# A change to a kernel

A Trainium2 kernel in raw Bass. Each change is traced through the code before it is run; then its result is given, and at the end why.

## The inputs

From the reference program:

~~~python
D_MODEL = 1024
BATCH = 1
SEQ = 512
DEPTH = 1
CHUNK = 64
Q_BLOCK = 128
MLA_HEADS = 8
MLA_NOPE = 64
MLA_ROPE = 32
MLA_QK = MLA_NOPE + MLA_ROPE
MLA_V = 64
Q_LORA = 256
KV_LORA = 128
ROPE_BASE = 10000.0
CA_HEADS = 8
CA_HEAD_DIM = 64
LEFT_CHUNKS = 8
BAND = (LEFT_CHUNKS + 1) * CHUNK
MAX_REL = 256
MLA_WIDTH = MLA_HEADS * MLA_V
CA_WIDTH = CA_HEADS * CA_HEAD_DIM
IN_WIDTHS = (Q_LORA, KV_LORA, MLA_ROPE, CA_WIDTH, CA_WIDTH, CA_WIDTH, D_MODEL, D_MODEL)
IN_WIDTH = Q_LORA + KV_LORA + MLA_ROPE + 3 * CA_WIDTH + 2 * D_MODEL
N_GROUPS = 4
EXPERTS_PER_GROUP = 8
N_EXPERTS = N_GROUPS * EXPERTS_PER_GROUP
TOP_K = 2
EXPERT_FF = 256
NORM_EPS = 1e-6
NEG_INF = -1e30
N_MOD = 6
D_MIX = 2 * D_MODEL
D_ATT = D_MIX // 2
ATT_HEAD_DIM = 64
ATT_HEADS = D_ATT // ATT_HEAD_DIM
ATT_STEPS = 128
DILATIONS = (1, 4, 16)
D_SSM = D_MIX - D_ATT
SSM_HEAD_DIM = 64
SSM_HEADS = D_SSM // SSM_HEAD_DIM
SSM_GROUPS = 2
SSM_STATE = 128
CONV_WIDTH = 4
CHUNK_2 = 128
NORM_EPS_2 = 1e-5
def setup_inputs(seed=0):
    out = dict(first_inputs(seed))
    for name, value in second_inputs(seed + 1).items():
        if name != "x":
            out[name + "_2"] = value
    return out
def setup_inputs(seed=0):
    import zlib
    import numpy as np
    out = dict(_drawn_inputs(seed))
    spreads = {}
    factors = {'g_mix': 3.245,
     'g_q': 8.0,
     'g_kv': 3.425,
     'b_re': 11.138,
     'conv_b_2': 3.549,
     'ln_b_2': 2.675,
     'b_rg': 5.2,
     'g_ffn': 2.872}
    for name, (base, spread) in spreads.items():
        noise = np.random.default_rng([zlib.crc32(name.encode()), seed]).standard_normal(out[name].shape)
        drawn = base * np.exp(spread * noise) if base else spread * noise
        out[name] = __import__('jax').numpy.asarray(drawn.astype(out[name].dtype))
    for name, factor in factors.items():
        out[name] = (out[name] * factor).astype(out[name].dtype)
    return out
~~~

## The kernel

This version passes the check below. Parts that the changes do not touch are left out, as marked.

~~~python
from contextlib import ExitStack
import numpy as np
import concourse.bass as bass
from concourse import mybir
F32 = mybir.dt.float32
F32R = mybir.dt.float32r
I32 = mybir.dt.int32
ALU = mybir.AluOpType
ACT = mybir.ActivationFunctionType
AX_X = mybir.AxisListType.X
P = 128
T = 512
TT = T // P
D = 1024
KT = D // P
RING = 8
# ... lines 17 to 20 left out
N_EXP, SLOTS = 32, 64
# ... lines 22 to 30 left out
OUT_ORDER = [(0, 0), (0, 1)] + [(i, s) for i in range(1, KT) for s in (1, 0)]
ALPHA = 2.0 ** 0.25
# ... lines 33 to 39 stand in the diff
V_NAMES = [("c", 8), ("b_ada", 48), ("g_mix", 8), ("g_ffn", 8), ("g_final", 8), ("g_q", 2), ("g_kv", 1),
           ("conv_w", 48), ("conv_b", 12), ("att_g", 8), ("ssm_g", 8), ("ln_g", 8), ("ln_b", 8),
# ... lines 42 to 53 left out
def build(nc, xT_d, vec_d, rows_d, pos_d, rel_d, wr_d, wdt_d, pre_d, moe_d, post_d, out_d):
    ctx = ExitStack()
    with ctx:
        def sb(name, shape, dt=F32):
            return ctx.enter_context(nc.sbuf_tensor(name, shape, dt))
        def sem(name):
            return ctx.enter_context(nc.semaphore(name))
# ... lines 61 to 64 left out
        ring, ring_r = region("ring", [P, PAIR_TILES, D])
        RA = sb("RA", [P, KT, T])
        RB, RBr = region("RB", [P, KT, T])
        RC, RCr = region("RC", [P, KT, T])
        RD, RDr = region("RD", [P, KT, T])
        RE, REr = region("RE", [P, KT, T])
        RF, RFr = region("RF", [P, KT, T])
        RG, RGr = region("RG", [P, KT, T])
        RH, RHr = region("RH", [P, KT, T])
        SB = sb("SB", [P, 2, T])
        PQ = sb("PQ", [P, 4, T])
        PB, SQ = PQ[:, 0:2, :], PQ[:, 2:4, :]
# ... lines 77 to 81 left out
        ones = sb("ones", [P, P])
# ... lines 83 to 85 left out
        small = sb("small", [P, 256])
# ... lines 87 to 92 left out
        ps = [ctx.enter_context(nc.psum_tensor(f"ps{i}", [P, T], F32)) for i in range(8)]
        ext_d = nc.dram_tensor("ext_scratch", [HG, 640], F32, kind="Internal").ap()
        exp_d = nc.dram_tensor("expert_rows", [ZERO_ROW + P, D], F32, kind="Internal").ap()
        mod = small[:, 8:56]
# ... lines 97 to 105 left out
        aneg = small[:, 120:136]
        tok_w = small[:, 144:152].rearrange("p (j t) -> p j t", j=2)
        tok_row = small[:, 152:160].bitcast(I32)
        slot_w = small[:, 160:162]
        strip_sum = small[:, 180:196]
# ... lines 111 to 117 stand in the diff
        def ada_mods(g, at):
            return at.rearrange("p (j b) -> p j b", b=4)
        def nmax(n, s):
            i = 140 + n % 2 * 2 + s
            return small[:, i:i + 1]
# ... lines 123 to 126 left out
            return tile[:, pair % 2 * 8:pair % 2 * 8 + 8]
        def probs(n):
# ... lines 129 to 134 stand in the diff
        cosT, sinT = PB[:, 0, :], PB[:, 1, :]
        qlT, kvT, krT = RH[:, 0:2, :], RH[:, 2, :], RH[:, 3, :]
        qnT, kvnT = RH[:, 4:6, :], RH[:, 6, :]
        qbT, kbT = RC[:, 0:4, :], RC[:, 4:8, :]
        vb, va = RF[:, 0:4, :], RF[:, 4:8, :]
# ... lines 140 to 184 left out
        w_ada = [sem(f"w_ada{n}") for n in range(3)]
# ... lines 186 to 199 left out
        w_late = [sem(f"w_late{n}") for n in range(RING - 4)]
        w_hi = sem("w_hi")
        w_split = sem("w_split")
        half_used = sem("half_used")
        ada_full = sem("ada_full")
        ada_ev = sem("ada_ev")
        ada_done = sem("ada_done")
        x_hi = sem("x_hi")
        x_lo = sem("x_lo")
        h_lo = sem("h_lo")
# ... lines 210 to 224 left out
        sq_ready = sem("sq_ready")
        sq_used = sem("sq_used")
# ... lines 227 to 229 left out
        acc = sem("acc")
        ev = [sem("ev0"), sem("ev1")]
# ... lines 232 to 268 left out
        ang_ok = sem("ang_ok")
        pos_in = sem("pos_in")
# ... lines 271 to 276 stand in the diff
        yd_full = sem("yd_full")
        yo_full = sem("yo_full")
# ... lines 279 to 301 left out
        mod_h = sem("mod_h")
# ... lines 303 to 310 left out
        def V(name, i=0, n=1):
            return vec[:, V_AT[name] + i:V_AT[name] + i + n]
        M_S1, M_G, M_O, M_Q2, M_XBC, M_Z, M_OUT = 0, 16, 40, 48, 72, 84, 100
        def home(m):
            return (m % 4) if m < M_Q2 else (m - M_Q2) % RING
        def part(m):
            return ring_r[:, RING + m % 4, :]
        def remainder(m):
            return ring_r[:, home(m), :]
        def pair_of(tile, k):
            return ring_r[:, tile:tile + 2, k * P:(k + 1) * P]
# ... lines 322 to 330 left out
        def arrival(m):
            if m < M_Q2:
                return w_in[m % 4], 16 * (m // 4 + 1), ring[:, home(m), :]
            n = m - M_Q2
            if n % RING < 4:
                return w_in[n % RING], 16 * (n // RING + 1 + M_Q2 // 4), ring[:, home(m), :]
            return w_late[n % RING - 4], 16 * (n // RING + 1), ring[:, home(m), :]
        def used(m):
            if M_V <= m < M_G:
                return acc, PE_V[(m - M_V) // 2] + 2
            if M_V2 <= m < M_XBC:
                return acc, PE_Q2 + 16 + (m - M_V2) // 2 * 2 + 2
            if M_Z <= m < M_OUT:
                return acc, z_tile(m - M_Z) + 1
            for first, e in ((M_XBC, PE_XBC), (M_Q2, PE_Q2), (M_O, PE_O)):
# ... lines 346 to 351 left out
        M_V, M_V2 = M_S1 + 12, M_Q2 + 16
# ... lines 353 to 381 left out
        def gu_done(p, n_over=0):
            return consumed(gu_at(p) + 3, n_over)
# ... lines 384 to 393 stand in the diff
            return w_ada[0], (16 if c == 0 else 32 * (c - 2))
        Z_BEHIND = 10
        PE_S1 = 0
        PE_U = PE_S1 + 14
        PE_V = (PE_S1 + 12, PE_U + 16)
        PE_OT = PE_V[1] + 2
        PE_O = PE_OT
        PE_H = PE_O + 8
        PE_Q2 = PE_H + 8
        PE_OT2 = PE_Q2 + 24
# ... lines 404 to 411 left out
        assert all(e % 2 == 0 for e in (PE_U, PE_OT, PE_O, PE_H, PE_Q2, PE_OT2, PE_XBC, PE_Z0, PE_YT, PE_ZB))
        def bank(e):
            if PE_XT <= e < PE_BT:
# ... lines 415 to 420 stand in the diff
                return PE_Z0
            return PE_ZA + i - 1 if i < Z_BEHIND else PE_ZB + i - Z_BEHIND
        def half(ap, h):
            return ap[(h % 2) * 64:(h % 2) * 64 + 64, h // 2, :]
        bias_hc = ring[:, 4:8, :].rearrange("p a (b c) -> p (a b) c", b=2)
# ... lines 426 to 441 left out
        ST_H1, ST_Q, ST_KV, ST_H2 = 0, 8, 10, 11
# ... lines 443 to 446 left out
        def _(sp):
            sp.dma_start(vec[:, :], vec_d).then_inc(c_in, 16)
            sp.dma_start(rows[:, :], rows_d.partition_broadcast(P)).then_inc(c_in, 16)
            def load_chunk(c):
# ... lines 451 to 458 stand in the diff
                    n = 17 + 3 * (2 * (c - 4) + b)
                    sp.dma_start(ring[:, 4 + 2 * b:6 + 2 * b, :],
                                 pre_d[n:n + 2].rearrange("t p d -> p t d")).then_inc(w_ada[0], 16)
            def load_tile(m):
# ... lines 463 to 476 stand in the diff
                if i % 2:
                    load_chunk(3 + i // 2)
            sp.wait_ge(ada_full, 10)
            sp.dma_start(ring[:, 4:7, :], pre_d[64:67].rearrange("t p d -> p t d")).then_inc(w_u, 16)
# ... lines 481 to 498 left out
            sp.wait_ge(acc, PE_O + 6)
            load_pair(4)
            load_pair(5)
            sp.wait_ge(acc, PE_O + KT)
            load_pair(6)
            load_pair(7)
            sp.wait_ge(ada_full, 12)
            load_pair(8)
            load_pair(9)
            sp.wait_ge(sq_used, ST_H2 + KT)
            load_pair(10)
            sp.wait_ge(acc, PE_H + 8)
# ... lines 511 to 516 left out
            with sp.Fori(0, n_over) as q:
                at = sp.value_load(units[0:1, 1, bass.ds(q, 1)], min_val=0, max_val=N_EXP - 1)
                for j in range(PAIR_LOADS):
                    if j % 2 == 0:
                        sp.wait_ge(moe_used, N_CUT + j // 2 + 1 - PASS + q * PASS)
                    sp.dma_start(moe_tile(j // 2)[:, j % 2 * D:j % 2 * D + D],
                                 moe_d[bass.ds(at * PAIR_LOADS + j, 1)].squeeze(0)).then_inc(w_moe[j // 2], 16)
# ... lines 524 to 529 left out
            for n in range(N_POST):
# ... lines 531 to 534 left out
                else:
                    sp.wait_ge(*used(M_Q2 + n - RING))
                sp.dma_start(ring[:, n % RING, :], post_d[stored_post(n)]).then_inc(arrival(M_Q2 + n)[0], 16)
            for k in range(KT):
                sp.wait_ge(fin_ok, k + 1)
                sp.dma_start(out_d[k * P:(k + 1) * P, :], RC[:, k, :]).then_inc(out_done, 16)
            sp.wait_ge(out_done, 16 * KT)
        @block.tensor
        def _(pe):
            mm = nc.tensor.matmul
            e_state = [0]
            def free_bank(e):
                assert e == e_state[0], (e, e_state[0])
                e_state[0] += 1
                if PE_Q2 + 4 <= e < PE_OT2:
                    pe.wait_ge(ev[e % 2], e // 2 - 1)
                elif PE_XT <= e < PE_BT:
                    if e >= PE_XT + 6:
                        b = e - PE_XT - 6
# ... lines 554 to 560 stand in the diff
                k_n = free or KT
                for k in range(k_n):
                    last = mm(bank(e)[:, :], w[:, k * P:(k + 1) * P], x(k), start=(k == 0), stop=(k == k_n - 1))
                last.then_inc(acc, 1)
            def split_tile(out, m, x, first=True, last=True, ready=None, n_k=KT):
                xh, xl = x
                pe.wait_ge(w_split, m + 1)
                for k in range(n_k):
                    if ready:
                        pe.wait_ge(*ready(k))
# ... lines 571 to 575 left out
            def split_column(e, m, x, ready=None):
                free_bank(e)
                split_tile(bank(e)[:, :], m, x, ready=ready).then_inc(acc, 1)
            def split_two(e, m, x, ready, between=None):
# ... lines 580 to 590 stand in the diff
                        last = mm(out, remainder(m + i)[:, w], xh(k), start=False, stop=(k == KT - 1))
                        if k == KT - 1:
                            last.then_inc(acc, 1)
                    if between:
                        between(k)
            def two(hi, lo):
                return (lambda k: hi[:, k, :]), (lambda k: lo[:, k, :])
            def split_pair_tok(e, m, x):
                xh, xl = x
                pe.wait_ge(w_split, m + 2)
                for t in range(TT):
# ... lines 602 to 610 left out
                    if t % 2:
                        last.then_inc(acc, 1)
            def stats(at, n, b, ks=None):
                for k in ks or range(n):
                    pe.wait_ge(sq_ready, at + k + 1)
                    mm(ps[b][:, :], ones[:, :], SQ[:, (at + k) % 2, :], start=(k == 0),
                       stop=(k == n - 1)).then_inc(sq_used, 1)
            def stats_summed(at, n, b):
                pe.wait_ge(sq_used, at + n - 2)
                mm(ps[b][:, :], ones[:, :], SQ[:, 1, :], start=True, stop=False).then_inc(sq_used, 1)
# ... lines 621 to 637 stand in the diff
                n = len(ADA_GROUPS[group])
                for m in range(4):
                    last = mm(ps[b][:, m * n:m * n + n], ada_rows[group][:, m * P:(m + 1) * P], strip_sum[:, 0:n],
                              start=True, stop=True)
                last.then_inc(ada_done, 1)
            def hT(k):
                return RB[:, k, :]
            def attend(groups):
# ... lines 646 to 648 left out
                def scores(n):
# ... lines 650 to 653 left out
                    if n in (2 * NPU, 2 * NPU + 1):
                        pe.wait_ge(ev[0], PE_OT2 // 2 + n % 2 - 1)
                        pe.wait_ge(ev[1], PE_OT2 // 2 + n % 2 - 1)
# ... lines 657 to 708 left out
                        spread(n // TT - 1)
                spread(last_n // TT - 1)
# ... lines 711 to 726 stand in the diff
                    stats(ST_Q, 2, 2)
# ... lines 728 to 734 stand in the diff
                    for i, (a, b) in enumerate(((0, 0), (0, 1), (1, 0))):
                        last = mm(bank(e)[:, :], w[a], x[b], start=(n == i == 0), stop=(n == len(pairs) - 1 and i == 2))
                last.then_inc(acc, 1)
# ... lines 738 to 760 left out
            for i in range(KT):
# ... lines 762 to 765 left out
                for s in range(2):
                    split_tile(ps[b + s][:, :], m + s, two(RBr, RGr)).then_inc(g_used, 1)
                pe.wait_ge(w_split, m + 3)
                for s in range(2):
                    for k in range(4 * s, 4 * s + 4):
# ... lines 771 to 776 left out
                        last = mm(out, remainder(m + 2)[:, w], REr[:, k, :], start=False, stop=(k % 4 == 3))
                last.then_inc(g_used, 1)
            pe.wait_ge(g_done, KT - 1)
            for i in range(KT):
                split_column(PE_O + i, M_O + i, two(RDr, RHr), ready=(lambda k: (g_done, k + 1)) if i == 0 else None)
# ... lines 782 to 788 stand in the diff
                pe.wait_ge(h_ok, k + 1)
                s = k % 2
# ... lines 791 to 796 left out
            for i in range(KT):
# ... lines 798 to 808 left out
                last.then_inc(acc, 1)
# ... lines 810 to 816 left out
            pe.wait_ge(ev[0], PE_Q2 // 2)
            pe.wait_ge(ev[1], PE_Q2 // 2)
# ... lines 819 to 830 left out
            def gate_up(p, at, unit, buf, gathered, q=0):
                for s in range(4):
                    pe.wait_ge(x_ev, gathered + s + 1)
                    pe.wait_ge(*moe_landed(at + s, q))
# ... lines 835 to 879 left out
            def down(p, at, q=0):
                pe.wait_ge(ht_ev, p + 1 + q)
                for f in range(2):
                    pe.wait_ge(*moe_landed(at + f, q))
# ... lines 884 to 1092 left out
            for i in range(KT):
# ... lines 1094 to 1097 left out
                for last in range(2):
# ... lines 1099 to 1104 left out
                    ready = None
                    if i == 0:
                        ready = (lambda k: (s_lo, k + 1)) if s else (lambda k: (x_lo, 16 + k + 1))
# ... lines 1108 to 1165 left out
        def _(act):
            A = nc.scalar.activation
            links = [0]
            def link(ins):
                links[0] += 1
                ins.then_inc(act_c, 1)
                act.wait_ge(act_c, links[0])
            def evict(e, what):
                pairs, scale = what
                act.wait_ge(acc, e + 1)
# ... lines 1176 to 1178 left out
            def norm(idx, at, n, b, src, ready, eps):
                for k in range(n):
                    ready(k)
                    if at + k >= 2:
                        act.wait_ge(sq_used, at + k - 1)
                    A(SQ[:, (at + k) % 2, :], src(k), ACT.Square).then_inc(sq_ready, 1)
                root(idx, at, n, b, eps)
            def square(at, k, src):
                act.wait_ge(sq_used, at + max(k - 1, 0))
                A(SQ[:, 0 if k else 1, :], src, ACT.Square).then_inc(sq_ready, 1)
            def root(idx, at, n, b, eps):
                act.wait_ge(sq_used, at + n)
# ... lines 1191 to 1194 left out
            def hi(m):
                s, count, tile = arrival(m)
                act.wait_ge(s, count)
                if m >= 4:
                    act.wait_ge(*used(m - 4))
                A(part(m), tile, ACT.Copy).then_inc(w_hi, 1)
            def attend(groups, before_last=None):
# ... lines 1202 to 1212 left out
                def evict_o(pair):
                    act.wait_ge(pv_done, TT * (pair + 1))
                    A(OT_DST[pair // PAIRS][:, pair % PAIRS, :], ps[6][:, :], ACT.Copy).then_inc(o_raw, 1)
                def evict_pt(n):
# ... lines 1217 to 1220 left out
                    A(turned_probs(n)[:, 1, 0:w], ps[5][:, 0:w], ACT.Copy).then_inc(pt_ready[1], 1)
# ... lines 1222 to 1237 left out
            act.wait_ge(c_in, 32)
            act.wait_ge(consts, 1)
# ... lines 1240 to 1246 stand in the diff
            hi(0)
# ... lines 1248 to 1261 stand in the diff
                    norm(1, ST_Q, 2, 2, lambda k: qlT[:, k, :], lambda k: None, eps1)
                if i == 9:
# ... lines 1264 to 1266 left out
            for k in range(3):
                A(RHr[:, k, :], RH[:, 4 + k, :], ACT.Copy).then_inc(u_hi, 1)
            act.wait_ge(w_u, 16)
            for j in range(2):
# ... lines 1271 to 1282 stand in the diff
            attend((0, 1))
            act.wait_ge(pt_full, 2 * NU)
            act.wait_ge(s_full, 2 * NU)
            for k in range(KT):
                act.wait_ge(o_ready, PAIRS + k + 1 if k < PAIRS else 2 * PAIRS)
                A(blocks(REr[:, k, :]), heads_out(k), ACT.Copy).then_inc(oab_hi, 1)
            for i in range(KT):
# ... lines 1290 to 1297 left out
                A(PB[:, i % 2, :], ps[b + 1][:, :], ACT.Tanh, scale=0.5).then_inc(g_tanh, 1)
# ... lines 1299 to 1310 left out
            for i in range(KT):
                e = PE_H + i
                t, feat = i // 2, slice(i % 2 * T, i % 2 * T + T)
                act.wait_ge(acc, e + 1)
                A(h2_hi[:, t, feat], bank(e)[:, :], ACT.Copy, scale=rinv_c[:, t:t + 1])
                A(h2_raw[:, t, feat], bank(e)[:, :], ACT.Copy, scale=rinv_c[:, t:t + 1]).then_inc(ev[i % 2], 1)
# ... lines 1317 to 1323 left out
            def turned_hidden(p, used_at, q=0):
# ... lines 1325 to 1327 left out
                A(hidT[:, p % 2, :, :], ps[2 + p % 2][:, 0:256].rearrange("p (f s) -> p f s", f=2),
                  ACT.Copy).then_inc(ht_ev, 1)
            def downs(p, used_at, q=0, rows=P):
# ... lines 1331 to 1333 left out
                A(Z[0:rows, p % 2, 0:T], ps[4][0:rows, :], ACT.Copy).then_inc(z_ev, 1)
                act.wait_ge(moe_used, used_at)
                A(Z[0:rows, p % 2, T:D], ps[5][0:rows, :], ACT.Copy).then_inc(z_ev, 1)
# ... lines 1337 to 1365 left out
            def weighted(t):
                act.wait_ge(g_in[t], 32)
                A(top_rows[0][:, t, :], top_rows[0][:, t, :], ACT.Copy, scale=tok_w[:, 0, t:t + 1]).then_inc(yw_ok, 1)
            def downs_split(p, used_at, q):
                u = p - last_p
                act.wait_ge(dn_half, p + 1 + q)
                A(late_z[:, u, 0, 0:T], ps[4][:, :], ACT.Copy, scale=slot_w[:, u:u + 1]).then_inc(late_hi, 1)
                act.wait_ge(moe_used, used_at)
                A(late_z[:, u, 0, T:D], ps[5][:, :], ACT.Copy, scale=slot_w[:, u:u + 1]).then_inc(late_hi, 1)
# ... lines 1375 to 1385 left out
            for k in range(KT):
                act.wait_ge(x1_ok, KT + k + 1)
                A(RBr[:, k, :], RA[:, k, :], ACT.Copy, scale=V("g_final", k)).then_inc(x_hi, 1)
                A(RC[:, k, :], RA[:, k, :], ACT.Square).then_inc(sq_ready, 1)
# ... lines 1390 to 1392 left out
            for i in range(24):
                if i < 22:
                    hi(M_Q2 + i + 4)
                if i >= 16:
                    act.wait_ge(col_ok, 1)
                    act.wait_ge(acc, PE_Q2 + i + 1)
# ... lines 1399 to 1417 left out
            for i in range(13):
                if i < 12:
                    hi(M_XBC + i + 2)
                    if i == 7:
                        act.wait_ge(heads_full, 1)
                        A(PTB[:, 0, :], ps[0][:, :], ACT.Copy).then_inc(heads_sb, 1)
                    if i == 10:
# ... lines 1425 to 1427 left out
                        A(tmp_t[:, :, :], tmp_t[:, :, :], ACT.Ln, bias=ones[:, 0:1]).then_inc(sp2, 1)
                    if i >= 2:
                        act.wait_ge(conv_ok, i - 1)
                    act.wait_ge(acc, PE_XBC + i + 1)
# ... lines 1432 to 1441 left out
            def gate_out(i):
# ... lines 1443 to 1445 left out
                act.wait_ge(acc, e + 1)
                A(zbuf(i), bank(e)[:, :], ACT.Silu).then_inc(ev[e % 2], 1)
            def gated(i):
# ... lines 1449 to 1451 left out
                else:
                    k = i - KT
                    square(ST_SS, k, RH[:, k, :])
                    A(RFr[:, k, :], RH[:, k, :], ACT.Copy, scale=V("ssm_g", k)).then_inc(s_hi, 1)
# ... lines 1456 to 1486 left out
            def mix_parts(dst, src, ks):
                for k in ks:
                    act.wait_ge(mixn, k + 1)
                    A(dst[:, k, :], src[:, k, :], ACT.Copy).then_inc(x_hi, 1)
# ... lines 1491 to 1505 left out
            for k in range(KT):
                act.wait_ge(cen_ok, k + 1)
                A(RB[:, k, :], RC[:, k, :], ACT.Square).then_inc(sq_ready, 1)
            act.wait_ge(d_ok, 1)
            A(SQ[:, 1, :], SQ[:, 0, :], ACT.Square).then_inc(sq_ready, 1)
            act.wait_ge(sq_used, ST_VAR + KT)
# ... lines 1512 to 1514 left out
            for k in range(KT):
                act.wait_ge(ln_ok, k + 1)
                A(RC[:, k, :], RC[:, k, :], ACT.Identity, bias=V("ln_b", k)).then_inc(fin_ok, 1)
        @block.vector
        def _(dve):
            v = nc.vector
            links = [0]
            def link(ins):
                links[0] += 1
                ins.then_inc(dve_c, 1)
                dve.wait_ge(dve_c, links[0])
            def evict(e, what):
                pairs, scale = what
                dve.wait_ge(acc, e + 1)
# ... lines 1529 to 1531 left out
            def lo(m):
                dve.wait_ge(w_hi, m + 1)
                v.tensor_tensor(remainder(m), arrival(m)[2], part(m).bitcast(F32), ALU.subtract).then_inc(w_split, 1)
            def sq_add(at, k):
# ... lines 1536 to 1542 stand in the diff
                def bias_max(n, s):
                    g, p, t = n // NPU, n % NPU // TT, T_ORDER[n % TT]
# ... lines 1545 to 1588 left out
            def angles(quarter, dst):
# ... lines 1590 to 1600 left out
                link(v.tensor_scalar(red, red, quarter * TWO_PI, 3.1415925, ALU.add, ALU.min))
                link(v.tensor_scalar(dst, red, -3.1415925, None, ALU.max))
# ... lines 1603 to 1636 stand in the diff
                    dve.wait_ge(ev[1], 2)
                    dve.wait_ge(zero_ok, 1)
                    link(v.tensor_scalar(sinT, sinT, V("sign"), None, ALU.mult))
# ... lines 1640 to 1654 left out
                if i == 10:
                    dve.wait_ge(rinv_ok, 3)
# ... lines 1657 to 1663 stand in the diff
                    v.tensor_tensor(RHr[:, 4 + k, :], RH[:, 4 + k, :], RHr[:, k, :].bitcast(F32), ALU.subtract).then_inc(u_split, 1)
                else:
                    high, low = u_parts(k - 3)
                    v.tensor_tensor(low, ring[:, 1 + k, :], high.bitcast(F32), ALU.subtract).then_inc(u_split, 1)
# ... lines 1668 to 1684 stand in the diff
                link(v.tensor_tensor(SB[:, 0, :], OTK[:, r, :], cosT, ALU.mult))
                link(v.tensor_tensor(SB[:, 1, :], PTB[:, r, :], sinT, ALU.mult))
                for h in range(4):
                    hh, o = 4 * r + h, 64 if h % 2 == 0 else 32
                    ins = v.tensor_tensor(RD[o:o + 32, hh, :], SB[32 * h:32 * h + 32, 0, :],
# ... lines 1690 to 1695 left out
            for k in range(KT):
# ... lines 1697 to 1699 left out
                v.tensor_tensor(blocks(RFr[:, k, :]), heads_out(k), blocks(REr[:, k, :].bitcast(F32)),
                                ALU.subtract).then_inc(oab_lo, 1)
            for i in range(KT):
# ... lines 1703 to 1713 left out
                v.tensor_tensor(RHr[:, i, :], SB[:, i % 2, :], RDr[:, i, :].bitcast(F32),
                                ALU.subtract).then_inc(g_done, 1)
            for i in range(KT):
# ... lines 1717 to 1721 left out
                dve.wait_ge(acc, e + 1)
                v.scalar_tensor_tensor(RA[:, i, :], bank(e)[:, :], gt1h[:, i:i + 1], RA[:, i, :], ALU.mult,
                                       ALU.add).then_inc(x1_ok, 1)
                dve.wait_ge(x1_ok, i + 1)
                dve.sem_inc(ev[e % 2], 1)
                if i == 0:
# ... lines 1728 to 1736 stand in the diff
            dve.wait_ge(lg_raw, 1)
            dve.wait_ge(rinv_ok, 4)
# ... lines 1739 to 1775 left out
            v.tensor_tensor(lane(16, 4), top2, top1, ALU.subtract).then_inc(sp1, 1)
# ... lines 1777 to 1787 left out
            for t in range(TT):
                dve.wait_ge(ev[0], PE_H // 2 + t + 1)
                dve.wait_ge(ev[1], PE_H // 2 + t + 1)
                v.tensor_tensor(h2_lo[:, t, :], h2_raw[:, t, :], h2_hi[:, t, :].bitcast(F32),
                                ALU.subtract).then_inc(h2t_ok, 1)
# ... lines 1793 to 1899 left out
            with dve.Fori(0, n_over) as q:
# ... lines 1901 to 1907 left out
                v.tensor_tensor(Xu, ps[GATHER_BANKS[0]][:, :].rearrange("p (k s) -> p k s", k=KT),
                                mod[:, 24:32].unsqueeze(2).to_broadcast([P, KT, SLOTS]), ALU.add).then_inc(x_ev, 1)
# ... lines 1910 to 1927 left out
            def late_rest(p, hf):
# ... lines 1929 to 1931 left out
                v.scalar_tensor_tensor(late_z[:, u, 1, x], ps[4 + hf][:, :], slot_w[:, u:u + 1],
                                       late_z[:, u, 0, x].bitcast(F32), ALU.mult, ALU.subtract).then_inc(z_ev, 1)
# ... lines 1934 to 1943 left out
            for k in range(KT + 1):
                if k < KT:
                    dve.wait_ge(yt_full, k + 1)
                    v.scalar_tensor_tensor(RA[:, k, :], ps[Y_BANKS[k]][:, :], mod[:, 40 + k:41 + k], RA[:, k, :], ALU.mult,
                                           ALU.add).then_inc(x1_ok, 1)
# ... lines 1949 to 1955 stand in the diff
            v.tensor_tensor(RC[:, 0:4, :], RC[:, 0:4, :], RC[:, 4:8, :], ALU.add).then_inc(sum_ok, 1)
            dve.wait_ge(sum_ok, 1)
            v.tensor_tensor(RC[:, 0:2, :], RC[:, 0:2, :], RC[:, 2:4, :], ALU.add).then_inc(sum_ok, 1)
            lo(M_Q2 + 2)
            lo(M_Q2 + 3)
            def scaled(i):
                dst, src, scale = q2_dst(i)
                dve.wait_ge(acc, PE_Q2 + i + 1)
# ... lines 1964 to 1985 left out
            for i in range(24):
# ... lines 1987 to 2005 left out
                if i >= 16:
                    k = i - 16
                    v.scalar_tensor_tensor(RA[:, k, :], RA[:, k, :], V("g_final", k), RINV[:, :], ALU.mult, ALU.mult)
            dve.wait_ge(ev[0], (PE_Q2 + 16) // 2)
            dve.wait_ge(ev[1], (PE_Q2 + 16) // 2)
# ... lines 2011 to 2017 stand in the diff
            dve.wait_ge(pv_done, 4 * NPU)
# ... lines 2019 to 2123 left out
            def state_rest(k):
                dve.wait_ge(s_hi, k + 1)
                v.scalar_tensor_tensor(RHr[:, k, :], RH[:, k, :], V("ssm_g", k), RFr[:, k, :].bitcast(F32), ALU.mult,
                                       ALU.subtract).then_inc(s_lo, 1)
# ... lines 2128 to 2132 left out
            for i in range(Z_BEHIND, 16):
                lo(M_Z + i + 2)
                if i < Z_BEHIND + 4:
                    for k in (2 * (i - Z_BEHIND), 2 * (i - Z_BEHIND) + 1):
                        v.scalar_tensor_tensor(RB[:, k, :], RB[:, k, :], V("att_g", k), RINV[:, :], ALU.mult,
                                               ALU.mult).then_inc(mixn, 1)
                if i == Z_BEHIND + 3:
                    dve.wait_ge(mixn, KT)
                    dve.sem_inc(rinv_used, 1)
# ... lines 2142 to 2148 stand in the diff
            gated(15)
            lo(M_OUT + 2)
            dve.wait_ge(rinv_ok, 7)
            def state_out(i):
                dve.wait_ge(*((acc, PE_OUT + 1) if i == 0 else (half_used, i + 1)))
# ... lines 2154 to 2158 left out
            for i in range(KT):
# ... lines 2160 to 2164 left out
                if 2 <= i < KT - 1:
# ... lines 2166 to 2168 left out
                    v.tensor_tensor(SQ[:, 1, :], first, RA[:, i - 1, :], ALU.add).then_inc(rsum_ok, 1)
# ... lines 2170 to 2175 left out
                dve.wait_ge(acc, e + 1)
                v.tensor_tensor(RA[:, i, :], RA[:, i, :], bank(e)[:, :], ALU.add).then_inc(r_ok, 1)
# ... lines 2178 to 2182 left out
            v.tensor_scalar(SQ[:, 0, :], ps[2][:, :], 1.0 / D, None, ALU.mult).then_inc(d_ok, 1)
            dve.wait_ge(d_ok, 1)
            def moved(k):
                v.tensor_tensor(RC[:, k, :], RC[:, k, :], SQ[:, 0, :], ALU.subtract).then_inc(d_ok, 1)
            moved(0)
            dve.wait_ge(sq_ready, ST_VAR + KT + 1)
            dve.wait_ge(sq_used, ST_VAR + KT - 1)
            v.scalar_tensor_tensor(SQ[:, 1, :], ps[5][:, :], 1.0 / D, SQ[:, 1, :], ALU.mult,
                                   ALU.subtract).then_inc(sq_used, 1)
# ... lines 2192 to 2201 left out
        def _(pool):
            g = nc.gpsimd
            links = [0]
            def link(ins):
                links[0] += 1
                ins.then_inc(pool_c, 1)
                pool.wait_ge(pool_c, links[0])
# ... lines 2209 to 2223 left out
            g.iota(iota64[:, :], [[1, SLOTS]], base=0, channel_multiplier=0, allow_small_or_imprecise_dtypes=True)
            pool.wait_ge(rev_in, 16)
# ... lines 2226 to 2236 stand in the diff
            link(g.memset(RD[0:32, 1:8:2, :], 0.0))
            pool.sem_inc(zero_ok, 1)
# ... lines 2239 to 2247 left out
            pool.wait_ge(sq_used, ST_H2)
            link(g.memset(SQ[:, :, :], 0.0))
            for i in range(MAX_OVER + 1):
                g.dma_start(exp_d[SURPLUS_ROW + i * P:SURPLUS_ROW + (i + 1) * P, :],
                            SQ[:, :, :].rearrange("p a b -> p (a b)")).then_inc(zero_out, 16)
# ... lines 2253 to 2326 left out
            for k in range(1, KT - 1):
                pool.wait_ge(sq_ready, ST_VAR + k + 1)
                if k > 1:
                    pool.wait_ge(sq_used, ST_VAR + k - 1)
                g.tensor_tensor(RB[:, 0, :], RB[:, 0, :], RB[:, k, :], ALU.add).then_inc(sq_used, 1)
            pool.wait_ge(d_ok, 1)
            pool.wait_ge(sq_ready, ST_VAR + KT)
            for k in range(KT - 2, KT):
                g.tensor_tensor(RC[:, k, :], RC[:, k, :], SQ[:, 0, :], ALU.subtract).then_inc(mixp, 1)
# ... lines 2336 to 2349 left out
    ada = _tiles(a["w_ada"][0])
# ... lines 2351 to 2400 left out
~~~

## The check

Each version is built for the chip and then run in the instruction-level simulator with its race detector on. The run must end, and the outputs must be finite and agree with the reference within bounds. A version can fail by a data race, a semaphore race, a deadlock, NaN or inf, wrong values, a read of memory that it has not written, or a refusal by the build. The simulator fills memory that was never written with NaN and refuses most reads of bytes that still belong to an earlier tile.

## Change 1, to the kernel above

~~~diff
--- before.py
+++ after.py
@@ -33,7 +33,8 @@
 SSM_H, SSM_P = 16, 64
 N_PRE = 16 + 48 + 3 + 24 + 8
 N_ADA = 48
-ADA_GROUPS = (range(0, 4), range(4, 10), range(10, 12))
+ADA_GROUPS = (range(2, 4), range(0, 2), range(4, 10), range(10, 12))
+ADA_FIRST = (2, 3, 0, 1)
 ADA_WIDE = max(len(g) for g in ADA_GROUPS)
 PAIR_TILES = 12
 N_POST = 8 * 3 + 12 + 8 + 8 + 16
@@ -111,7 +112,7 @@
         half_sum = small[:, 196:232]
         rinv_c = small[:, 232:236]
         late_w = small[:, 164:180].rearrange("p (t e) -> p t e", t=TT)
-        ada_rows = [RF[:, 4, :], RF[:, 5, :], RC[:, 4, :]]
+        ada_rows = [RF[:, 4, :], RF[:, 5, :], RF[:, 4, :], RC[:, 4, :]]
         def ada_cols(g, at):
             n = len(ADA_GROUPS[g])
             return at[:, 0:4 * n].rearrange("p (b j) -> p j b", j=n)
@@ -129,6 +130,11 @@
             return (SB, PB)[n % 2]
         def turned_probs(n):
             return (PTB, OTK)[n % 2]
+        shift_parts = RFr[:, 6, 0:2 * KT].rearrange("p (k s) -> p k s", s=2)
+        shift_rows = RF[0:2, 7, 0:2 * P]
+        shift_cols = small[:, 236:238]
+        def h1_square(k):
+            return SQ[:, 1, :] if k == 0 else (PB, SQ)[k % 2][:, 0, :]
         def zbuf(i):
             return (SB, PB)[i % 4 // 2][:, i % 2, :]
         ext_row = PTB[0:HG, :, :].rearrange("p a b -> p (a b)")[:, 0:640]
@@ -271,6 +277,7 @@
         zero_ok = sem("zero_ok")
         ext_ok = sem("ext_ok")
         h2t_ok = sem("h2t_ok")
+        shift_full = sem("shift_full")
         sp1 = sem("sp1")
         sp2 = sem("sp2")
         xg_ok = sem("xg_ok")
@@ -384,10 +391,9 @@
         def dn_done(p, n_over=0):
             return consumed(dn_at(p) + 1, n_over)
         def chunk_tiles(c):
-            if c == 2:
-                return RH[:, :, :].rearrange("p (t a) c -> p t (a c)", t=4)
-            a = 8 if c == 1 else 4
-            return ring[:, a:a + 4, :]
+            if c in (1, 2):
+                return (RE, RH)[c - 1][:, :, :].rearrange("p (t a) c -> p t (a c)", t=4)
+            return ring[:, 4:8, :]
         def chunk_landed(c):
             if c in (1, 2):
                 return w_ada[c], 16
@@ -415,6 +421,8 @@
                 return ps[e - PE_XT]
             if PE_YT <= e < PE_ZB:
                 return ps[YT_BANKS[e - PE_YT]]
+            if e < PE_S1 + 2:
+                return ps[e - PE_S1]
             return ps[(e - PE_Q2) % 4] if PE_Q2 <= e < PE_OT2 else ps[6 + e % 2]
         def z_tile(i):
             if i == 0:
@@ -451,8 +459,9 @@
                 if c < 4:
                     if c == 3:
                         sp.wait_ge(ada_full, 1)
+                    at = 4 * ADA_FIRST[c]
                     sp.dma_start(chunk_tiles(c),
-                                 pre_d[4 * c:4 * c + 4].rearrange("t p d -> p t d")).then_inc(w_ada[c % 3], 16)
+                                 pre_d[at:at + 4].rearrange("t p d -> p t d")).then_inc(w_ada[c % 3], 16)
                     return
                 sp.wait_ge(ada_full, c)
                 for b in range(2):
@@ -463,14 +472,17 @@
                 if m >= 4:
                     sp.wait_ge(*used(m - 4))
                 sp.dma_start(ring[:, home(m), :], pre_d[stored(m)]).then_inc(w_in[m % 4], 16)
-            load_chunk(0)
             for a in (0, 4):
                 sp.dma_start(RA[:, a:a + 4, :],
                              xT_d[a * P:(a + 4) * P, :].rearrange("(k p) t -> p k t", p=P)).then_inc(x_in, 16)
-            for c in range(1, 4):
-                load_chunk(c)
-            for m in range(4):
-                load_tile(m)
+            load_chunk(0)
+            load_chunk(1)
+            load_tile(0)
+            load_tile(1)
+            load_chunk(2)
+            load_chunk(3)
+            load_tile(2)
+            load_tile(3)
             load_chunk(4)
             for i in range(4, 14):
                 load_tile(i)
@@ -554,7 +566,7 @@
                         pe.wait_ge(ev[b], (PE_XT + 1 - b) // 2)
                 elif PE_YT <= e < PE_ZB:
                     pe.wait_ge(ev[e % 2], PE_YT // 2 + (e >= PE_YT + 6))
-                elif e >= 2 and not PE_Q2 + 2 <= e < PE_OT2:
+                elif e >= 4 and not PE_Q2 + 2 <= e < PE_OT2:
                     pe.wait_ge(ev[e % 2], e // 2)
             def column(e, w, x, free=None):
                 free_bank(e)
@@ -580,11 +592,12 @@
                 xh, xl = x
                 free_bank(e)
                 free_bank(e + 1)
-                pe.wait_ge(w_split, m + 2)
                 for k in range(KT):
                     pe.wait_ge(*ready(k))
                     w = slice(k * P, (k + 1) * P)
                     for i in range(2):
+                        if k == 0:
+                            pe.wait_ge(w_split, m + i + 1)
                         out = bank(e + i)[:, :]
                         mm(out, part(m + i)[:, w], xh(k), start=(k == 0), stop=False)
                         mm(out, part(m + i)[:, w], xl(k), start=False, stop=False)
@@ -621,17 +634,18 @@
                 pe.wait_ge(sq_ready, at + n)
                 mm(ps[b][:, :], ones[:, :], SQ[:, 0, :], start=False, stop=True).then_inc(sq_used, 1)
             def ada_chunk(c):
-                group = [g for g in range(3) if c in ADA_GROUPS[g]][0]
-                j = c - ADA_GROUPS[group][0]
+                n = ADA_FIRST[c] if c < 4 else c
+                group = [g for g in range(4) if n in ADA_GROUPS[g]][0]
+                j = n - ADA_GROUPS[group][0]
                 pe.wait_ge(*chunk_landed(c))
-                if c == 10:
-                    pe.wait_ge(ada_ev, 1)
+                if c in (4, 10):
+                    pe.wait_ge(ada_ev, group - 1)
                 mine = slice(ADA_WIDE - 1 - j, ADA_WIDE - 1 - j + 32)
                 for k in range(KT):
                     g = k % 4
                     last = mm(ps[3 + group % 2][32 * g:32 * g + 32, :], cpad[:, k, mine],
                               chunk_tiles(c)[:, :, k * P:(k + 1) * P], start=(j == 0 and k < 4),
-                              stop=(c == ADA_GROUPS[group][-1] and k >= 4))
+                              stop=(n == ADA_GROUPS[group][-1] and k >= 4))
                 last.then_inc(ada_full, 1)
             def ada_turn(group, b):
                 pe.wait_ge(ada_ev, group + 1)
@@ -711,16 +725,33 @@
             pe.wait_ge(consts, 1)
             pe.wait_ge(cact_ok, 1)
             ada_chunk(0)
+            stats_summed(ST_H1, KT, 2)
             ada_chunk(1)
-            stats_summed(ST_H1, KT, 2)
-            ada_chunk(2)
-            ada_chunk(3)
-            ada_turn(0, 0)
+            ada_turn(0, 5)
             h = two(RBr, RGr)
-            split_two(PE_S1, M_S1, h, lambda k: (h_lo, k + 1))
-            ada_chunk(4)
+            def shift_chunks(k):
+                if k in (3, 5):
+                    ada_chunk(2 + k // 5)
+                if k == 6:
+                    ada_turn(1, 5)
+            def shift_products():
+                pe.wait_ge(mod_h, KT + 1)
+                for k in range(KT):
+                    mm(ps[5][0:2, P:3 * P], shift_parts[:, k, :], pair_of(RING, k), start=(k == 0), stop=False)
+                    last = mm(ps[5][0:2, P:3 * P], shift_parts[:, k, :], pair_of(0, k), start=False, stop=(k == KT - 1))
+                last.then_inc(shift_full, 1)
+            def shift_turn():
+                pe.wait_ge(mod_h, KT + 2)
+                for i in range(2):
+                    last = mm(ps[5][:, i:i + 1], shift_rows[:, i * P:(i + 1) * P], ones[0:2, 0:1], start=True, stop=True)
+                last.then_inc(shift_full, 1)
+            split_two(PE_S1, M_S1, h, lambda k: (h_lo, k + 1), shift_chunks)
+            shift_products()
             for i in range(2, 12):
-                split_column(PE_S1 + i, M_S1 + i, h)
+                split_column(PE_S1 + i, M_S1 + i, h, ready=(lambda k: (h_lo, KT + k + 1)) if i == 2 else None)
+                if i == 2:
+                    shift_turn()
+                    ada_chunk(4)
                 if i % 2:
                     ada_chunk(4 + i // 2)
                 if i == 7:
@@ -728,7 +759,7 @@
                 if i == 9:
                     stats(ST_KV, 1, 2)
             split_pair_tok(PE_V[0], M_V, h)
-            ada_turn(1, 1)
+            ada_turn(2, 5)
             def up(e, pairs):
                 free_bank(e)
                 for n, (w, x) in enumerate(pairs):
@@ -782,7 +813,7 @@
                 if i in (2, 6):
                     ada_chunk(10 + i // 6)
                 if i == 7:
-                    ada_turn(2, 5)
+                    ada_turn(3, 5)
             stats_summed(ST_H2, KT, 2)
             pe.wait_ge(w_small, 32)
             for k in range(KT):
@@ -1240,7 +1271,9 @@
             A(cpad[:, :, ADA_WIDE - 1], V("c", 0, 8), ACT.Silu).then_inc(cact_ok, 1)
             act.wait_ge(x_in, 32)
             for k in range(KT):
-                square(ST_H1, k, RA[:, k, :])
+                if k >= 3:
+                    act.wait_ge(sq_used, k - 2)
+                A(h1_square(k), RA[:, k, :], ACT.Square).then_inc(sq_ready, 1)
             root(0, ST_H1, KT, 2, eps1)
             act.wait_ge(ext_ok, 1)
             act.dma_start(ext_d, ext_row[:, :]).then_inc(ext_out, 16)
@@ -1248,14 +1281,24 @@
             hi(1)
             for k in range(KT):
                 act.wait_ge(mod_h, k + 1)
+                A(RBr[:, k, :], RD[:, k, :], ACT.Copy).then_inc(x_hi, 1)
+                if k in (4, 6):
+                    hi(k // 2)
+            act.wait_ge(mod_h, KT + 1)
+            act.wait_ge(acc, PE_S1 + 2)
+            for k in range(KT):
                 A(RBr[:, k, :], RD[:, k, :], ACT.Identity, bias=mod[:, k:k + 1]).then_inc(x_hi, 1)
             for i in range(12):
-                hi(i + 2)
+                if i >= 2:
+                    hi(i + 2)
                 if i == 6:
                     act.wait_ge(ang_ok, 2)
                     A(sinT, sinT, ACT.Sin)
                     A(cosT, cosT, ACT.Sin).then_inc(rope_ok, 1)
-                if i % 2:
+                if i == 1:
+                    act.wait_ge(mod_h, KT + 3)
+                    A(qlT[:, 1, :], bank(PE_S1 + 1)[:, :], ACT.Identity, bias=shift_cols[:, 1:2]).then_inc(ev[1], 1)
+                elif i % 2:
                     evict(PE_S1 + i, s1_dst(i))
                 if i == 7:
                     act.wait_ge(ev[0], 1)
@@ -1271,12 +1314,12 @@
                 A(u_parts(j)[0], ring[:, 4 + j, :], ACT.Copy).then_inc(u_hi, 1)
             evict(PE_V[0] + 1, v_dst(PE_V[0] + 1, 1))
             A(u_parts(2)[0], ring[:, 6, :], ACT.Copy).then_inc(u_hi, 1)
-            hi(M_V + 2)
-            hi(M_V + 3)
             act.wait_ge(ext_out, 16)
             for c in range(16):
                 if c % 2:
                     evict(PE_U + c, u_dst(c))
+                if c in (3, 5):
+                    hi(M_V + 2 + c // 4)
             act.dma_start(bias_hc, bass.AP(ext_d.tensor, 0, [[1, P], [640, HG], [1, T]])).then_inc(bias_in, 16)
             evict(PE_V[1] + 1, v_dst(PE_V[1] + 1, 3))
             act.wait_ge(lat_ok, 1)
@@ -1536,7 +1579,7 @@
                 dve.wait_ge(sq_ready, at + k + 1)
                 v.tensor_tensor(SQ[:, 1, :], SQ[:, 1, :], SQ[:, 0, :], ALU.add).then_inc(sq_used, 1)
             def ada_out(group):
-                dve.wait_ge(ada_full, ADA_GROUPS[group][-1] + 1)
+                dve.wait_ge(ada_full, (2, 4, 10, 12)[group])
                 v.tensor_copy(ada_rows[group], ps[3 + group % 2][:, :]).then_inc(ada_ev, 1)
             def attend(groups, before_last=None):
                 first, last_n = groups[0] * NPU, (groups[-1] + 1) * NPU
@@ -1603,34 +1646,57 @@
                 dve.sem_inc(ang_ok, 1)
             dve.wait_ge(c_in, 32)
             for k in range(1, KT - 1):
-                sq_add(ST_H1, k)
+                dve.wait_ge(sq_ready, k + 1)
+                if k >= 2:
+                    dve.wait_ge(sq_used, k - 1)
+                v.tensor_tensor(SQ[:, 1, :], SQ[:, 1, :], h1_square(k), ALU.add).then_inc(sq_used, 1)
             ada_out(0)
-            lo(0)
             dve.wait_ge(ada_done, 1)
-            link(v.tensor_tensor(ada_mods(0, mod[:, 0:16]), ada_cols(0, ps[0]), ada_mods(0, V("b_ada", 0, 16)), ALU.add))
+            link(v.tensor_tensor(ada_mods(0, mod[:, 8:16]), ada_cols(0, ps[5]), ada_mods(0, V("b_ada", 8, 8)), ALU.add))
             link(v.scalar_tensor_tensor(A1, mod[:, 8:16], 1.0, V("g_mix", 0, 8), ALU.add, ALU.mult))
             dve.wait_ge(rinv_ok, 1)
+            def scaled_rest(k):
+                dve.wait_ge(x_hi, k + 1)
+                v.tensor_tensor(RGr[:, k, :], RD[:, k, :], RBr[:, k, :].bitcast(F32), ALU.subtract).then_inc(h_lo, 1)
             def h_rest(k):
-                dve.wait_ge(x_hi, k + 1)
+                dve.wait_ge(x_hi, KT + k + 1)
                 v.scalar_tensor_tensor(RGr[:, k, :], RD[:, k, :], mod[:, k:k + 1], RBr[:, k, :].bitcast(F32),
                                        ALU.add, ALU.subtract).then_inc(h_lo, 1)
             for k in range(KT):
                 v.scalar_tensor_tensor(RD[:, k, :], RA[:, k, :], A1[:, k:k + 1], RINV[:, :], ALU.mult,
                                        ALU.mult).then_inc(mod_h, 1)
                 if k:
-                    h_rest(k - 1)
-            h_rest(KT - 1)
+                    scaled_rest(k - 1)
+            scaled_rest(KT - 1)
             dve.sem_inc(rinv_used, 1)
             dve.wait_ge(w_split, 2)
+            lo(2)
+            lo(3)
+            ada_out(1)
+            dve.wait_ge(ada_done, 2)
+            link(v.tensor_tensor(ada_mods(1, mod[:, 0:8]), ada_cols(1, ps[5]), ada_mods(1, V("b_ada", 0, 8)), ALU.add))
+            link(v.tensor_copy(shift_parts[:, :, 0], mod[:, 0:8]))
+            v.tensor_tensor(shift_parts[:, :, 1], mod[:, 0:8], shift_parts[:, :, 0].bitcast(F32), ALU.subtract).then_inc(mod_h, 1)
+            for k in range(KT):
+                h_rest(k)
+                if k == 3:
+                    dve.wait_ge(shift_full, 1)
+                    v.tensor_copy(shift_rows, ps[5][0:2, P:3 * P]).then_inc(mod_h, 1)
             for i in range(12):
-                lo(i + 2)
+                if i >= 2:
+                    lo(i + 2)
                 if i == 1:
                     dve.wait_ge(w_small, 32)
                     v.tensor_copy(w_r[:, :, 0:36], w_r_in)
                     v.tensor_copy(wdt[:, :, :], wdt_in)
                 if i in (4, 5):
                     angles(0.25 * (i - 4), (sinT, cosT)[i - 4])
-                if i % 2 == 0:
+                if i == 0:
+                    dve.wait_ge(shift_full, 2)
+                    v.tensor_copy(shift_cols, ps[5][:, 0:2]).then_inc(mod_h, 1)
+                    dve.wait_ge(mod_h, KT + 3)
+                    v.tensor_scalar(qlT[:, 0, :], bank(PE_S1)[:, :], shift_cols[:, 0:1], None, ALU.add).then_inc(ev[0], 1)
+                elif i % 2 == 0:
                     evict(PE_S1 + i, s1_dst(i))
                 if i == 7:
                     dve.wait_ge(rope_ok, 1)
@@ -1657,7 +1723,7 @@
                     v.scalar_tensor_tensor(kvnT, kvT, V("g_kv"), RINV[:, :], ALU.mult, ALU.mult).then_inc(lat_n, 1)
                     dve.wait_ge(lat_n, 3)
                     dve.sem_inc(rinv_used, 1)
-            ada_out(1)
+            ada_out(2)
             def u_lo(k):
                 dve.wait_ge(u_hi, k + 1)
                 if k < 3:
@@ -1668,17 +1734,18 @@
             for k in range(5):
                 u_lo(k)
             evict(PE_V[0], v_dst(PE_V[0], 0))
-            u_lo(5)
-            lo(M_V + 2)
-            lo(M_V + 3)
-            dve.wait_ge(ada_done, 2)
-            v.tensor_tensor(ada_mods(1, mod[:, 16:40]), ada_cols(1, ps[1]), ada_mods(1, V("b_ada", 16, 24)),
+            dve.wait_ge(ada_done, 3)
+            v.tensor_tensor(ada_mods(2, mod[:, 16:40]), ada_cols(2, ps[5]), ada_mods(2, V("b_ada", 16, 24)),
                             ALU.add).then_inc(mod_ok, 2)
             dve.wait_ge(mod_ok, 2)
             link(v.scalar_tensor_tensor(A2, mod[:, 32:40], 1.0, V("g_ffn", 0, 8), ALU.add, ALU.mult))
             link(v.tensor_scalar(gt1h, mod[:, 16:24], 0.5, None, ALU.mult))
             for c in range(0, 16, 2):
                 evict(PE_U + c, u_dst(c))
+                if c == 2:
+                    u_lo(5)
+                if c in (4, 6):
+                    lo(M_V + 2 + c // 6)
             for r in range(2):
                 dve.wait_ge(ev[0], (PE_U + 4 + 2 * r) // 2 + 1)
                 dve.wait_ge(ev[1], (PE_U + 5 + 2 * r) // 2 + 1)
@@ -1728,9 +1795,9 @@
                     dve.wait_ge(g_used, 24)
                 v.tensor_scalar(RB[:, i, :], RA[:, i, :], A2[:, i:i + 1], None, ALU.mult).then_inc(h_ok, 1)
                 if i == 6:
-                    ada_out(2)
-            dve.wait_ge(ada_done, 3)
-            link(v.tensor_tensor(ada_mods(2, mod[:, 40:48]), ada_cols(2, ps[5]), ada_mods(2, V("b_ada", 40, 8)), ALU.add))
+                    ada_out(3)
+            dve.wait_ge(ada_done, 4)
+            link(v.tensor_tensor(ada_mods(3, mod[:, 40:48]), ada_cols(3, ps[5]), ada_mods(3, V("b_ada", 40, 8)), ALU.add))
             def lane(a, n):
                 return SB[:, 0, a:a + n]
             L = OTK[:, 1, 0:144].rearrange("p (t n) -> p t n", t=TT)
@@ -1949,7 +2016,7 @@
                 if k == 0:
                     lo(M_Q2 + 1)
                 if k:
-                    dve.wait_ge(x_hi, KT + k)
+                    dve.wait_ge(x_hi, 2 * KT + k)
                     v.scalar_tensor_tensor(RFr[:, k - 1, :], RA[:, k - 1, :], V("g_final", k - 1),
                                            RBr[:, k - 1, :].bitcast(F32), ALU.mult, ALU.subtract).then_inc(x_lo, 1)
             dve.wait_ge(sq_ready, ST_F + KT)
@@ -2011,7 +2078,7 @@
             dve.sem_inc(rinv_used, 1)
             def x_rest(ks):
                 for k in ks:
-                    dve.wait_ge(x_hi, 16 + k + 1)
+                    dve.wait_ge(x_hi, 24 + k + 1)
                     v.tensor_tensor(RDr[:, k, :], RA[:, k, :], RCr[:, k, :].bitcast(F32), ALU.subtract).then_inc(x_lo, 1)
             attend((2, 3), lambda: x_rest(range(3)))
             x_rest(range(3, KT))
@@ -2142,7 +2209,7 @@
                 gated(i - 2)
                 if Z_BEHIND < i <= Z_BEHIND + 4:
                     for k in (2 * (i - Z_BEHIND - 1), 2 * (i - Z_BEHIND - 1) + 1):
-                        dve.wait_ge(x_hi, 24 + k + 1)
+                        dve.wait_ge(x_hi, 32 + k + 1)
                         v.tensor_tensor(REr[:, k, :], RB[:, k, :], RGr[:, k, :].bitcast(F32),
                                         ALU.subtract).then_inc(x_lo, 1)
             gated(14)
@@ -2226,11 +2293,10 @@
             g.tensor_copy(ext_row[:, 0:255], ext_row[:, 255:256].to_broadcast([HG, 255])).then_inc(ext_ok, 1)
             link(g.memset(MASK[:, :], 0.0))
             g.memset(MASK[0:64, 448:512], NEG)
-            pool.wait_ge(w_hi, 2)
-            pool.wait_ge(w_split, 1)
-            g.tensor_tensor(remainder(1), arrival(1)[2], part(1).bitcast(F32), ALU.subtract).then_inc(w_split, 1)
-            pool.wait_ge(w_split, 2)
-            pool.wait_ge(h_lo, KT)
+            for m in range(2):
+                pool.wait_ge(w_hi, m + 1)
+                g.tensor_tensor(remainder(m), arrival(m)[2], part(m).bitcast(F32), ALU.subtract).then_inc(w_split, 1)
+            pool.wait_ge(h_lo, 2 * KT)
             g.memset(RE[96:128, 0:8:2, :], 0.0)
             g.memset(RE[0:32, 1:8:2, :], 0.0)
             g.memset(RD[96:128, 0:8:2, :], 0.0)
~~~

### Trace

1. The diff, in order.
 - `ADA_GROUPS` goes from 3 to 4 groups, with `ADA_FIRST` giving the load order.
 - `ada_rows` uses RF[4], RF[5], RF[4], RC[4].
 - `shift_parts` (RF[6]), `shift_rows` (RF[7]), `shift_cols` (small 236:238), `h1_square` and semaphore `shift_full` are new.
 - `chunk_tiles` puts chunk 1 in RE, chunk 2 in RH and the rest in ring[4:8].
 - `bank(0)` and `bank(1)` become ps[0] and ps[1], and the `free_bank` threshold moves from 2 to 4.
 - The SP load order changes.
 - `split_two` waits on `w_split` per tile.
 - PE gets `shift_chunks`, `shift_products` and `shift_turn`, which use ps[5].
 - ACT copies RD to RB first without the shift, then again with it. `hi(2)` and `hi(3)` move earlier.
 - DVE does `scaled_rest`, then the shift parts, then `h_rest`, and finishes `qlT[:, 0, :]` with `shift_cols`.
 - The `x_hi` counts rise by 8.
 - Pool makes remainders 0 and 1, and its `h_lo` wait is 16.

2. Could the squares overwrite each other? The buffers are k=0 SQ1, k=1 SQ0, k=2 PB0, k=3 SQ0 and so on to k=7 SQ0. ACT at k=3 waits `sq_used` 1, which is the add of k=1. At k=4 it waits 2 (add of k=2), and at k=7 it waits 5 (add of k=5). DVE adds k=1..6 make `sq_used` 6. `stats_summed` waits 6 and adds two, and `root` waits 8. Closed by `act.wait_ge(sq_used, k - 2)`.

3. Chunk landing. Chunk 0 takes w_ada[0] to 16. Chunk 3 is issued after `sp.wait_ge(ada_full, 1)` and takes it to 32 = 32*(3-2). Chunk 4 adds 32, making 64 = 32*2. Chunks 1 and 2 have their own semaphores at 16. Chunk 0 loads tiles 8..11 (n=2) and chunk 2 loads tiles 0..3 (n=0), matching `n = ADA_FIRST[c]` on PE. The counts agree.

4. Group banks. Groups 0, 1, 2, 3 use ps[3], ps[4], ps[3], ps[4]. Chunk 4 (group 2) waits `ada_ev` 1 and chunk 10 (group 3) waits 2, so each bank has been copied out first. `ada_out` waits 2, 4, 10, 12, which are the chunk totals. Group 2 writes RF[4] again after `ada_turn(0)`, whose `ada_done` 1 DVE has waited for. This holds.

5. Do RE and RH get reused too soon? Chunk 1 is read before `split_two`. Pool's RE memset waits `h_lo` 16. The last eight of those increments follow `x_hi` 9 and up, which follow ACT's `act.wait_ge(acc, PE_S1 + 2)`. Chunk 2 in RH is read at k=3 of `split_two`, and qlT is written later, after mod_h 11. The Trainium skill's TensorE page says matmuls complete in program order, so the `acc` count covers chunk reads issued before it.

6. Could the early PE/ACT/DVE loop deadlock? `split_two` needs `h_lo` 1..8, which come from `scaled_rest`, fed by x_hi 1..8 and `w_split` 1, 2 from Pool. `ada_turn(1)` at k=6 needs `ada_ev` 2, and DVE reaches `ada_out(1)` after `lo(2)` and `lo(3)`. Those need w_hi 3, 4, from ACT at k=4 and k=6, whose tiles SP issues after chunk 3, itself waiting only on `ada_full` 1. `shift_products` needs mod_h 9. DVE at `h_rest(3)` waits shift_full 1, and column 2 waits h_lo up to 16 after that. `shift_turn` waits mod_h 10, already given at k=3. `shift_cols` gives 11. No cycle.

7. ps[5] sharing. DVE reads `ada_cols(1, ps[5])` before mod_h 9, and PE writes columns 128:384 after mod_h 9. The copy to `shift_rows` precedes mod_h 10, and `shift_turn` writes after mod_h 10. The rows operand has K=2 against `ones[0:2, 0:1]`, both starting at partition 0. Closed.

8. Banks. Evictions of e=0 and e=1 read ps[0] and ps[1]. Columns 2 and 3 take fresh ps[6] and ps[7]. e=4 waits ev[0] 2, meaning e=0 and e=2 are evicted. Closed.

9. `w_split`. Pool gives 1 and 2, and DVE's first `lo(2)` follows `dve.wait_ge(w_split, 2)`, so the increments stay ordered between engines. Remainders 0 and 1 lie in home tiles ring[0], ring[1], and high parts 0 and 1 in ring[8], ring[9].

10. Who overwrites those four tiles, now that `shift_products` reads them a second time? The reads are `pair_of(RING, k)`, ring[8:10], and `pair_of(0, k)`, ring[0:2], for k=0..7. They start after `pe.wait_ge(mod_h, KT + 1)` and end with shift_full 1. For ring[8], `hi(4)` is the next writer. It sits at i=2 on ACT, after i=1 waited mod_h 11, which DVE gives after shift_full 2. The high parts are protected.

11. For ring[0], the next writer is `load_tile(4)` on SP: `sp.wait_ge(*used(m - 4))`, then a DMA into `ring[:, home(4), :]` = ring[0]. Before it, `load_chunk(4)` waits `ada_full` 4, met at k=5 inside `split_two`. `used(0)` ends in left-out lines that the diff does not change. The printed branches count `acc` after the tile's own column, so tile 0 would be freed at `acc` 1, and tile 1 at 2.

12. `split_two` raises `acc` at k=7: 1 for i=0, then 2 for i=1. Both come before `shift_products`, which is later in PE order and further held until mod_h 9. At `acc` 1, SP may issue tile 4 into ring[0]; at `acc` 2, tile 5 into ring[1] via `load_tile(5)`. No line makes SP wait for `shift_full`, whose printed waiter is DVE alone. So a DMA writes ring[0] and ring[1] while PE reads remainders 0 and 1 for the shift product, with nothing ordering them.

13. Might another wait cover it? ACT's acc-2 wait and Pool's waits do not gate SP. `load_chunk(5)`, waiting `ada_full` 5 (after column 2), comes after `load_tile(5)`, too late. The DMA's latency is no order. A hidden `used(0)` demanding `acc` 3 or more would close it, and nothing printed points to that.

14. The `x_hi` offsets (2*KT, 24, 32) each rise by the 8 extra copies. The later `u_lo(5)`, `hi(M_V + 2)` and `lo(M_V + 2)` moves keep their order per engine. No further fault shows there.

15. Ranking: the one finding is the DMA refill of ring[0:2] unordered with `shift_products`' reads, present on every schedule; a race detector should report it ahead of any value mismatch. The forecast is a data race, with the hidden tail of `used` as the remaining doubt.

Verdict before the run: it fails with a data race (chance of passing: 14 in 100).

### Result

The version failed with a data race.

~~~text
RaceCondition: Single-core race (core 0)
WRITE(ring) without proper synchronization with prior op READ(ring_r) which is PE instruction #92, but this WRITE is only synchronized with PE instructions through #87. The current op is SDMA packets on HWDGE queue of SP (qSPDynamicHW) engines 0,1,2,3,4,5,6,7,8,9,10,11,12,13,14,15 (#14 on engine 0).
Prior Instruction I-758 :  PE Matmult out=[dt.float32@ps5_set+128:[[512, 2], [1, 256]]] in=[dt.float32r@ring_r_set:[[12288, 128], [1024, 2], [1, 128]], dt.float32r@RF_r_set+3072:[[4096, 128], [1, 2]]] start_tensor_calc=False stop_tensor_calc=False tile_size=(128, 32) tile_position=(0, 0) 
Current Instruction I-69 :  SP DMACopy wait:S[acc]>=1 out=[dt.float32@ring_set:[[12288, 128], [1, 1024]]] in=[dt.float32@in_w_pre_set+3670016:[[1024, 128], [1, 1024]]] queue=qSPDynamicHW mode=Copy oob_is_err=True cce_op=AluOpType.bypass single_packet=False ant_dge_precooked=True  update:S[w_in0]+=16
~~~

## Trying a fix

Step 12 found it: I-69, which waits for `acc` 1, is tile 4's DMA into `ring[0]`; PE matmul I-758 (#92) is the `pair_of(0, k)` read in `shift_products`, beyond the synchronized #87. SP needs `shift_full` 1 before tiles 4 and 5.

~~~diff
--- before.py
+++ after.py
@@ -485,4 +485,5 @@
             load_tile(3)
             load_chunk(4)
+            sp.wait_ge(shift_full, 1)
             for i in range(4, 14):
                 load_tile(i)
~~~

The last shift product raises `shift_full` to 1, so one SP wait protects both `ring[0]` and `ring[1]` from tiles 4 and 5. Those products need only tiles 0 to 3 and chunks 0 to 3, all issued earlier, so no cycle arises. The second increment comes later on PE, so the count is safe. A second fault may remain, for example in left-out users of `PB` or `small`. Chance of passing: 77 in 100.

The patched version passed the check.

The pass confirms that one SP wait for `shift_full` 1 orders tiles 4 and 5 behind the shift products; the patched version was not run on a chip. It cures the fault: both loads now start only after the products are done. The forecast's "need only tiles 0 to 3 and chunks 0 to 3" is false: the products also need, through `mod_h`, the x loads that fill `RA` and the `vec` and `rows` loads counted by `c_in`, all issued earlier too.

## Why change 1 failed

Before the change, `split_two` was the last printed reader of remainders 0 and 1, and its `acc` increment came on its last matmul for each tile, so the count sufficed.

The deciding rule is in the Trainium skill's overview: engines synchronise only through semaphores, and unsynced access to the same memory is a real hazard. On a chip the product could read the weights of tile 4 in place of remainder 0 (not run).

The trace in hindsight. Steps 11 and 12 decided it. Step 11 rested on the left-out end of `used`, and step 13 kept open a count of 3 or more; the message settles that for tile 0. Tile 1's count of 2 is still inferred. The patched version shares what steps 2 to 10 and 14 describe, and its pass in the simulator is consistent with them. No second fault was named.

To carry over. When a change adds a later read of a buffer that a DMA refills, check that the refill's own wait, or one before it on the issuing engine, counts an increment made after that new read, not only after the former last reader.
